# A change to a kernel

A Trainium2 kernel in raw Bass. Each change is traced through the code before it is run; then its result is given, and at the end why.

## The inputs

From the reference program:

~~~python
D_MODEL = 1024
BATCH = 1
SEQ = 256
DEPTH = 1
PLE_DIM = 256
EPS = 1e-6
SSD_HEADS = 16
SSD_HEAD_DIM = 64
SSD_INNER = SSD_HEADS * SSD_HEAD_DIM
SSD_GROUPS = 2
SSD_STATE = 64
SSD_CONV = 4
SSD_CHUNK = 128
SSD_CONV_CH = SSD_INNER + 2 * SSD_GROUPS * SSD_STATE
ATT_HEADS = 16
ATT_HEAD_DIM = 64
ATT_INNER = ATT_HEADS * ATT_HEAD_DIM
MOBA_BLOCK = 256
MOBA_TOPK = 3
MOBA_QCHUNK = 16
ROPE_THETA = 10000.0
IN_SPLITS = (SSD_INNER, SSD_CONV_CH, SSD_HEADS, ATT_INNER, ATT_INNER, ATT_INNER, D_MODEL, D_MODEL)
IN_WIDTH = 7440
N_GROUPS = 4
EXPERTS_PER_GROUP = 8
TOPK_IN_GROUP = 2
D_EXPERT = 256
CHUNK = 64
HEAD_SIZE = 64
D_RWKV = D_MODEL
N_RWKV_HEADS = D_RWKV // HEAD_SIZE
D_CONV = D_MODEL
CONV_WIDTH = 31
D_DECAY_LORA = 64
D_AAA_LORA = 64
D_GATE_LORA = 128
D_FF = 4 * D_MODEL
N_BRANCHES = 2
RMS_EPS = 1e-6
LN_EPS = 1e-5
GN_EPS = 64e-5
DECAY_OFFSET = 0.5
COL_RKV = 3 * D_RWKV
COL_GLU = 2 * D_CONV
COL_GATE = N_BRANCHES * D_MODEL
_drawn_inputs = setup_inputs
def setup_inputs(seed=0):
    out = dict(first_inputs(seed))
    for name, value in second_inputs(seed + 1).items():
        if name != "x":
            out[name + "_2"] = value
    return out
def setup_inputs(seed=0):
    import zlib
    import numpy as np
    out = dict(_drawn_inputs(seed))
    spreads = {}
    factors = {'b_router_group': 8.0,
     'b_router_expert': 3.037,
     'ple_norm_w': 5.988,
     'b_gate_2': 3.402,
     'aaa_a0_2': 4.016,
     'k_k_2': 47.617,
     'k_a_2': 3.591,
     'ln_x_g_2': 4.08,
     'ln_x_b_2': 8.0,
     'conv_b_2': 4.31,
     'conv_ln_g_2': 3.192,
     'conv_ln_b_2': 8.0,
     'norm_ff_g_2': 3.181}
    for name, (base, spread) in spreads.items():
        noise = np.random.default_rng([zlib.crc32(name.encode()), seed]).standard_normal(out[name].shape)
        drawn = base * np.exp(spread * noise) if base else spread * noise
        out[name] = __import__('jax').numpy.asarray(drawn.astype(out[name].dtype))
    for name, factor in factors.items():
        out[name] = (out[name] * factor).astype(out[name].dtype)
    return out
~~~

## The kernel

This version passes the check below. Parts that the changes do not touch are left out, as marked.

~~~python
import math
from contextlib import ExitStack
import numpy as np
import concourse.bass as bass
from concourse import mybir
F32 = mybir.dt.float32
F32R = mybir.dt.float32r
I32 = mybir.dt.int32
ALU = mybir.AluOpType
ACT = mybir.ActivationFunctionType
AX = mybir.AxisListType
ds = bass.ds
P = 128
SEQ = 256
NT = SEQ // P
D = 1024
KC = D // P
# ... lines 18 to 21 left out
TW = 512
# ... lines 23 to 27 left out
NH, DH = 16, 64
# ... lines 29 to 45 left out
Q_GATE = Q_PLE
Q_IN2 = Q_GATE + 8
# ... lines 48 to 58 left out
        at = sum(x.shape[1] for x in parts)
# ... lines 60 to 87 left out
class Order:
    def __init__(self, eng, sem):
        self.eng, self.sem, self.base, self.n = eng, sem, 0, 0
    def mark(self, ins):
        ins.then_inc(self.sem, 1)
        self.n += 1
    def settle(self):
        self.eng.wait_ge(self.sem, self.base + self.n)
# ... lines 96 to 107 left out
        self.sem, self.before = sem, before
    def at(self, n):
        return self.sem, self.before + n
# ... lines 111 to 133 left out
def build(nc, A, out):
    ctx = ExitStack()
    with ctx:
        def sb(name, shape, dt=F32):
            return ctx.enter_context(nc.sbuf_tensor(name, shape, dt))
        def sem(name):
            return ctx.enter_context(nc.semaphore(name))
# ... lines 141 to 145 left out
        mul = sb("mul", [P, 3, KC])
# ... lines 147 to 158 left out
        bank = [ctx.enter_context(nc.psum_tensor(f"bank{b}", [P, 512], F32)) for b in range(8)]
# ... lines 160 to 184 left out
        quarter_done = sem("quarter_done")
# ... lines 186 to 220 left out
        def split_low(eng, n, i=0, per=0, width=QF):
            s = n % RING
            eng.wait_ge(hi_ready, n + 1 + per * i)
            ins = (nc.vector if split_by_vector(n) else nc.gpsimd).tensor_tensor(
# ... lines 225 to 265 left out
        class Turn:
# ... lines 267 to 292 left out
            def act(self, act, used, chunks=range(KC)):
                wait_from(act, quarter_done, used)
                for k in chunks:
                    if k % 2 == 0:
                        act.wait_ge(*self.written(k // 2 + 1))
                    scale = 1.0 if self.gain is None else self.gain[:, k:k + 1]
                    nc.scalar.activation(self.hi[:, k, :], self.part(k), ACT.Copy if self.gain is None else ACT.Identity,
                                         scale=scale).then_inc(self.high, 1)
            def dve(self, dve, chunks=range(KC)):
                for k in chunks:
                    dve.wait_ge(self.high, self.chunks + 2 * (k // 2) + 2)
                    hi = self.hi[:, k, :].bitcast(F32)
                    if self.gain is None:
                        ins = nc.vector.tensor_tensor(self.lo[:, k, :], self.part(k), hi, ALU.subtract)
                    else:
                        ins = nc.vector.scalar_tensor_tensor(out=self.lo[:, k, :], in0=self.part(k),
# ... lines 309 to 320 left out
        class RmsNorm:
# ... lines 322 to 351 left out
            def dve(self, dve, order, gain=None):
                self.dve_factor(dve, order)
                for t in range(NT):
                    if gain is None:
                        ins = nc.vector.tensor_scalar(by_chunk(self.xn[:, t, :]), in_rows(self.src[:, t, :]),
                                                      self.stat[:, t:t + 1], None, ALU.mult)
                    else:
                        ins = nc.vector.scalar_tensor_tensor(out=self.src[:, t, :], in0=self.src[:, t, :],
# ... lines 360 to 509 left out
            def tile(p):
                if p - 2 >= EVAC1:
                    pe.wait_ge(rot_ready, NT * (p - 1 - EVAC1))
                elif p >= 2:
                    pe.wait_ge(evac_in, NT * (p - 1))
                for q in range(4):
                    if p == 0:
                        pe.wait_ge(*turn_a.done(2 * q + 2))
                    wide_quarter(pe, Q_IN + 4 * p + q, q, in_banks(p), t0h, t0l, COLUMNS1[p][1])
                    for part in within.get((p, q), ()):
                        part(pe)
                    if q == 2 and SUMS_AT <= p < SUMS_AT + 4:
                        pe_sums(pe, p - SUMS_AT)
                    if q == 3 and SUMS_AT < p <= SUMS_AT + 4:
                        pe_diagonal(pe, p - SUMS_AT - 1)
# ... lines 525 to 542 left out
        def act_in(act):
# ... lines 544 to 556 left out
            def evac(p):
                act.wait_ge(quarter_done, Q_IN + 4 * p + 4)
                if p == 0:
                    act.wait_ge(early_ready, 2)
                c, width = COLUMNS1[p]
                for t in range(NT):
                    nc.scalar.activation(proj[:, t, c:c + width], in_banks(p)[t][:, 0:width], ACT.Copy,
                                         scale=xfactor[:, t:t + 1]).then_inc(evac_in, 1)
# ... lines 565 to 662 left out
        def dve_ssd(dve, order):
# ... lines 664 to 699 left out
            for chunks in (range(8), range(8, XCH)):
                for w in range(4):
                    for c in chunks:
# ... lines 703 to 705 left out
                        else:
                            ins = nc.vector.scalar_tensor_tensor(out=convT[:, c, :] if w == 3 else partial1(c),
# ... lines 708 to 757 left out
            def differences(q):
                for t in range(NT):
                    dve.wait_ge(abc_done, 2 * q + t + 1)
                    wait_from(dve, mt_ready, 2 * (q - 1) + t + 1)
                    for h in range(4):
                        e = 4 * q + h
                        ins = nc.vector.tensor_scalar(dif[:, t, h, :], bank[6 + t][:, h * P:(h + 1) * P],
# ... lines 765 to 912 left out
        def dve_attention(dve, order):
# ... lines 914 to 951 left out
            for c in range(2):
# ... lines 953 to 963 left out
                dve.wait_ge(quarter_done, Q_OUT + 4 * c + 4)
# ... lines 965 to 971 left out
        def act_attention(act):
            def step(i):
                for z in range(4):
# ... lines 975 to 979 left out
                    nc.scalar.activation(sc[z][:, P:384], sc[z][:, P:384], ACT.Exp, bias=amax[:, z, 1:2],
                                         scale=DH ** -0.5, accum_out=asum[:, x, 1, h:h + 1]).then_inc(exped, 1)
# ... lines 982 to 1073 left out
        NG, EG = 4, 8
        JOBS = NG + 1
        xgf = lay(0, KC, P)
        pick = lay(1024, JOBS, NT, P)
        back = lay(2304, JOBS, NT, P)
        ysum = lay(3840, D)
# ... lines 1080 to 1120 left out
        silu_done, hid_ready, hid_turned, hid_high, hid_low = (
            sem(s) for s in ("silu_done", "hid_ready", "hid_turned", "hid_high", "hid_low"))
        ysum_ready, scattered, x_added = (sem(s) for s in ("ysum_ready", "scattered", "x_added"))
# ... lines 1124 to 1140 left out
        def sp_experts(sp):
            def block(E, m, i=0, per=0):
                if not (isinstance(E, int) and E == N_EXP - 1):
                    for q in range(4):
                        gu_loads(sp, m + q, E + 1, q, i, per)
                    m += 4
                for c in range(2):
                    down_load(sp, m + c, E, c, i, per)
            for q in range(4):
                gu_loads(sp, Q_MOE + q, 0, q)
            sp.wait_ge(quarter_done, Q_OUT + 1)
# ... lines 1152 to 1171 left out
        def act_router(act):
            act.wait_ge(router_loaded, 64)
            nc.scalar.activation(rwh[:, :, :], rw, ACT.Copy).then_inc(rw_high, 1)
# ... lines 1175 to 1190 left out
            for t in range(NT):
                nc.scalar.activation(by_chunk(xn[:, t, :]), in_rows(xres[:, t, :]), ACT.Copy,
                                     scale=stat[:, t:t + 1]).then_inc(norm_m.normed, 1)
# ... lines 1194 to 1204 left out
        def act_gather_half(act, b):
            act.wait_ge(xg_raw, b + 1)
            ready = half_high.sem if b == 0 else xg_high
            nc.scalar.activation(t0h[:, 4 * b:4 * b + 4, 0:P], xgf[:, 4 * b:4 * b + 4, :], ACT.Copy).then_inc(ready, 1)
# ... lines 1209 to 1260 left out
        def dve_router(dve, order):
# ... lines 1262 to 1276 left out
            def first_max(hot, val, top, tmp, rev, n, ready=None):
# ... lines 1278 to 1281 left out
                ins = nc.vector.tensor_tensor(hot, tmp, wide(r1[7], n), ALU.is_equal)
                if ready is None:
                    order.step(ins)
                else:
                    ins.then_inc(ready, 1)
# ... lines 1287 to 1298 left out
            def picks(jobs):
                for j in jobs:
                    for t in range(NT):
                        ins = nc.vector.tensor_scalar(pick[:, j, t, :], con("slot"), key[:, t, j:j + 1], None, ALU.is_equal)
                        if (j, t) != (jobs[-1], NT - 1):
                            order.mark(ins)
                ins.then_inc(picked, 1)
# ... lines 1306 to 1347 left out
            nc.vector.tensor_copy(comb.rearrange("p j e -> p (j e)"), bank[2][:, 16:16 + EG * JOBS]).then_inc(comb_ready, 1)
# ... lines 1349 to 1359 left out
        def dve_gather(dve, J, halves=range(2)):
# ... lines 1361 to 1366 left out
        def act_gather(act, J, par):
            act.wait_ge(xg_raw, 2 * J + 2)
            nc.scalar.activation(t0h[:, :, par * P:(par + 1) * P], xgf, ACT.Copy).then_inc(xg_high, 1)
# ... lines 1370 to 1373 left out
        def pe_experts(pe):
            pe.wait_ge(zeroed, 1)
            def gate_up(n, q, E, e_par, par, u, per):
                if q == 0:
                    pe.wait_ge(hid_ready, E + 1)
# ... lines 1379 to 1391 left out
                mm.then_inc(quarter_done, 1)
            def turn_hidden(E, e_par):
                pe.wait_ge(hid_ready, E + 3)
# ... lines 1395 to 1398 left out
            def down(n, c, E, e_par, u, per, first=False, last=False):
                if c == 0:
                    pe.wait_ge(hid_low, E + 1)
# ... lines 1402 to 1404 left out
                for h in range(2):
                    f = slice(512 * h, 512 * h + 512)
                    nc.tensor.matmul(bank[4 + h][:, :], hh, whi[:, s, f], start=first, stop=False, skip_group_check=True)
                    nc.tensor.matmul(bank[4 + h][:, :], hl, whi[:, s, f], start=False, stop=False, skip_group_check=True)
                wait_low(pe, n, u, per)
                for h in range(2):
# ... lines 1411 to 1421 stand in the diff
                if first and J:
                    pe.wait_ge(ysum_ready, 2 * J)
                for c in range(2):
                    down(m + c, c, E, b, i, per, first and c == 0, last and c == 1)
# ... lines 1426 to 1432 left out
            pe.wait_ge(back_ready, 1)
            for J in range(NG):
                n = first_of(J)
# ... lines 1436 to 1442 stand in the diff
                if J < NG - 1:
                    if J:
                        pe.wait_ge(x_added, 4 * J)
                    pe_gather(J + 1)
                block(J, EG * J + 6, 0, n + 36)
                if J < NG - 1:
                    pe.wait_ge(xg_low, J + 2)
                block(J, EG * J + 7, 1, n + 42, last=True)
# ... lines 1451 to 1453 left out
            pe_ple_unit(pe, 0, 1)
        def pe_scatter(pe, J):
            pe.wait_ge(ysum_ready, 2 * J)
# ... lines 1457 to 1472 stand in the diff
                nc.scalar.activation(sg[e_par], bank[e_par][:, 0:DE], ACT.Silu).then_inc(silu_done, 1)
            def high(E, e_par):
                act.wait_ge(hid_turned, E + 1)
                nc.scalar.activation(t1h[:, 2 * e_par:2 * e_par + 2, 0:P],
                                     bank[2][:, 0:2 * P].rearrange("p (c s) -> p c s", c=2),
                                     ACT.Copy).then_inc(hid_high, 1)
            def block(E, b, m, gate_quarter, i=0, per=0, gather=None):
                more = not (isinstance(E, int) and E == N_EXP - 1)
                early = 2 if isinstance(E, int) and E == 0 else 1
                if more:
                    for q in range(early):
                        split_high(act, m + q, i, per)
                silu(b, gate_quarter, i)
                if more:
                    for q in range(early, 4):
                        split_high(act, m + q, i, per)
                    m += 4
                if gather is not None:
                    act_gather(act, gather, gather % 2)
                high(E, b)
                for c in range(2):
                    split_high(act, m + c, i, per)
            for J in range(NG):
                n = first_of(J)
                block(EG * J, 0, n, n - 3 if J else n - 1)
# ... lines 1498 to 1503 left out
        def dve_experts(dve):
            def hidden(J, e, E, e_par):
                dve.wait_ge(silu_done, E + 1)
# ... lines 1507 to 1509 left out
            def low(E, e_par):
                dve.wait_ge(hid_high, E + 1)
# ... lines 1512 to 1515 left out
            def group_done(J):
                dve.wait_ge(quarter_done, first_of(J) + JOB - (4 if J == NG - 1 else 0))
                if J:
                    dve.wait_ge(x_added, 4 * J)
                for h in range(2):
                    nc.vector.tensor_copy(ysum[:, 512 * h:512 * h + 512], bank[4 + h][:, :]).then_inc(ysum_ready, 1)
            def block(J, e, b, m, i=0, per=0):
                E = EG * J + e
                more = not (isinstance(E, int) and E == N_EXP - 1)
                hidden(J, e, E, b)
                if more:
                    for q in range(2 if isinstance(E, int) and E == 0 else 0, 4):
                        split_low(dve, m + q, i, per)
                    m += 4
                if isinstance(e, int) and J:
                    if e == 0:
                        group_done(J - 1)
                    if e == 1:
                        dve_scatter(dve, J)
                if isinstance(e, int) and e == 6 and J < NG - 1:
                    dve_gather(dve, J + 1)
                low(E, b)
                for c in range(2):
                    split_low(dve, m + c, i, per)
# ... lines 1540 to 1558 left out
        def sp_overflow(sp):
            with sp.If(overflowing(sp) == 1):
# ... lines 1561 to 1564 left out
                with sp.Fori(0, EG) as e:
                    sp.wait_ge(ov["zeroed"], e + 1)
                    for j, name in enumerate(("w_exp_gate", "w_exp_up")):
                        v = A[name][0].rearrange("g e (p k) n -> p (g e) k n", k=KC)[:, ds(g * EG + e, 1), :, :]
                        sp.dma_start(over_gu[:, :, DE * j:DE * j + DE].unsqueeze(1), v).then_inc(ov["loaded"], 16)
                    v = A["w_exp_down"][0].rearrange("g e (p k) n -> p (g e) k n", k=2)[:, ds(g * EG + e, 1), :, :]
                    sp.dma_start(over_d.unsqueeze(1), v).then_inc(ov["loaded"], 16)
        def pe_overflow(pe):
            with pe.If(overflowing(pe) == 1):
                pe.wait_ge(ple_copied, 2)
                pe.wait_ge(x_added, 4 * NG)
# ... lines 1576 to 1595 left out
                pe.wait_ge(ov["zeroed"], EG + 1)
# ... lines 1597 to 1610 left out
        def dve_overflow(dve):
            with dve.If(overflowing(dve) == 1):
                dve.wait_ge(x_added, 4 * NG)
                dve_gather(dve, NG)
                dve_gather_low(dve, NG, 0)
                nc.vector.memset(ysum, 0.0).then_inc(ov["zeroed"], 1)
                with dve.Fori(0, EG) as e:
# ... lines 1618 to 1625 left out
                    nc.vector.tensor_tensor(ysum[:, 0:512], ysum[:, 0:512], bank[4][:, :], ALU.add).then_inc(ov["summed"], 1)
                    nc.vector.tensor_tensor(ysum[:, 512:D], ysum[:, 512:D], bank[5][:, :], ALU.add).then_inc(ov["zeroed"], 1)
                for z in range(4):
# ... lines 1629 to 1631 left out
                    nc.vector.tensor_tensor(o, o, bank[(3, 6, 7, 1)[z]][:, :], ALU.add).then_inc(ov["added"], 1)
                dve.wait_ge(ov["added"], 4)
            dve.wait_ge(x_added, 4 * NG)
# ... lines 1635 to 1638 left out
        turn_p = Turn(xres, chunk_gain("ple_norm_w"), ph, pl)
        norm_f = RmsNorm(xres, lay(12232, NT, D), factors[:, 4:8], 2, scales=False)
        norm_g = RmsNorm(xres, lay(4096, NT, D), factors[:, 8:12], scales=False)
# ... lines 1642 to 1647 stand in the diff
        g2 = carve(12272, D)
        kk_row = carve(13296, D)
        def lora_load(act, dst, src):
# ... lines 1651 to 1657 stand in the diff
                lora_load(act, dst[64:65, :], A[b])
            lora_load(act, g2, A["gate_g2_2"][0])
        def lora_third(act):
            lora_load(act, kk_row, row(A["k_k_2"][0], D))
            lora_load(act, gate_bias, A["b_gate_2"])
            taps = A["conv_w_2"][0].rearrange("w (k p) -> (w k) p", p=P)
            lora_load(act, rows2[:, 0, :], taps[0:P, :])
            lora_load(act, rows2[0:120, 1, :], taps[P:248, :])
            lora_load(act, rows2[120:128, 1, :], A["conv_b_2"][0].rearrange("(k p) -> k p", p=P))
# ... lines 1667 to 1684 left out
        def act_ple(act):
# ... lines 1686 to 1691 left out
            def gate(h):
                act.wait_ge(quarter_done, Q_GATE + 4 * h + 4)
                for t in range(NT):
                    nc.scalar.activation(sgate[:, t, 512 * h:512 * h + 512], bank[2 * h + t][:, :],
                                         ACT.Sigmoid, scale=norm_p.stat[:, t:t + 1]).then_inc(gated, 1)
# ... lines 1697 to 1724 left out
        glu = lay(6144, NT, 2 * D)
        gates = lay(10240, NT, 2 * D)
        hT = lay(0, KC, SEQ)
        lora_lerp = lay(2048, KC, SEQ)
# ... lines 1729 to 1738 left out
        lora_in = carve(6384, KC, SEQ)
# ... lines 1740 to 1748 left out
        evac2 = Again(evac_in, NT * EVAC1)
        lora_loaded = Again(router_loaded, 64)
        glu_ready = Again(y_gated, NT)
# ... lines 1752 to 1771 left out
        lora_act = Again(dt_exp, 2)
        lora_done = Again(cum_done, 1)
        lora_ready = Again(dec_ready, 2)
# ... lines 1775 to 1786 stand in the diff
                for q in range(4):
                    n = Q_IN2 + 4 * p + q
                    load(sp, n, [(pair_view(raw, n, TW), v[:, 2 * q:2 * q + 2, c * TW:(c + 1) * TW])])
            load_square(sp, Q_CONV, A["w_conv_proj_2"][0], order="(p k) n -> p k n")
            w = A["w_rwkv_proj_2"][0].rearrange("(k p) n -> p k n", k=KC)
            def rwkv(j):
                q, c = RWKV_TILES[j]
                load(sp, Q_RWKV + j, [(pair_view(raw, Q_RWKV + j, TW), w[:, 2 * q:2 * q + 2, c * TW:(c + 1) * TW])])
# ... lines 1795 to 1801 left out
            rwkv(5)
            sp.wait_ge(*heads_gated.at(5))
            rwkv(6)
# ... lines 1805 to 1811 stand in the diff
            return bank[6 + c % 4 // 2][:, (c % 2) * SEQ:(c % 2) * SEQ + SEQ]
        def pe_in2(pe):
            def turn_scales():
# ... lines 1815 to 1820 left out
                pe.wait_ge(*scale_row_ready.at(1))
                nc.tensor.matmul(bank[7][:, 0:SEQ], con("ones")[0:1, :], scale_row[:, 0:SEQ], start=True, stop=True
                                 ).then_inc(scales_turned.sem, 1)
# ... lines 1824 to 1829 stand in the diff
                for q in range(4):
                    if p >= GATES2 and q == 0:
                        pe.wait_ge(*lora_loaded.at(N_LORA))
                        f = slice((p - GATES2) * TW, (p - GATES2 + 1) * TW)
                        for t in range(NT):
                            nc.tensor.matmul(dst[t][:, :], scale_row[:, SEQ + t * P:SEQ + (t + 1) * P], gate_bias[:, f],
                                             start=True, stop=False)
                    if p == 0:
                        if q == 1:
                            turn_g.pe(pe, [(gate_used, 4)], (2, 3))
                        pe.wait_ge(*turn_g.done(2 * q + 2))
                    wide_quarter(pe, Q_IN2 + 4 * p + q, q, dst, t0h, t0l, begun=p >= GATES2)
                    if between is not None and q == 1:
                        between()
            def turn_u(half):
                pe.wait_ge(*glu_ready.at(2 * half + 2))
                for b in range(2):
                    for kk in range(2):
                        for t in range(NT):
                            c = (4 * half + 2 * b + kk) * P
                            tr = nc.tensor.transpose(bank[4 + b][:, kk * SEQ + t * P:kk * SEQ + (t + 1) * P],
                                                     glu[:, t, c:c + P], ident)
                    tr.then_inc(u_turned.sem, 1)
            def first_chunks():
                pe.wait_ge(*lora_loaded.at(N_LORA))
# ... lines 1855 to 1857 left out
                turn_u(0)
# ... lines 1859 to 1865 left out
            for j in range(2):
                c = slice(j * P, (j + 1) * P)
                for k in range(KC):
                    nc.tensor.matmul(lora_middle(j), lora_in[:, k, c], hT[:, k, :], start=k == 0, stop=False)
                for k in range(KC):
# ... lines 1871 to 1879 stand in the diff
                mid, w = ((dT, w2), (aT, a2))[j]
                pe.wait_ge(*(lora_ready.at(2 * z) if z else u_copied.at(4)))
                for h in range(2):
# ... lines 1883 to 1900 left out
        def act_in2(act):
# ... lines 1902 to 1904 left out
            split_high(act, Q_IN2 + 3)
            norm_f.act_root(act)
            lora_second(act)
# ... lines 1908 to 1916 stand in the diff
                act.dma_start(rowbuf[p % 2], row(A["mu_rkv_2"][0][(p - RKV2) * TW:(p - RKV2 + 1) * TW], TW)
                              ).then_inc(row_loaded[p % 2], 16)
            def evac(p):
                act.wait_ge(quarter_done, Q_IN2 + 4 * p + 4)
# ... lines 1921 to 1930 stand in the diff
                    for t in range(NT):
                        nc.scalar.activation(gates[:, t, f], bank[b + t][:, :], ACT.Sigmoid,
                                             scale=in2_scale[:, t:t + 1]).then_inc(evac2.sem, 1)
                else:
                    f = slice((p - RKV2) * TW, (p - RKV2 + 1) * TW)
                    wait_from(act, shift_done, NT * (p - RKV2 - 1))
                    act.wait_ge(row_used, NT * (p - RKV2 + 1))
                    s = shifted[p % 2]
                    act.dma_start(s[1:SPREAD + 1, :, :], rkv[0:SPREAD, :, f]).then_inc(shift_loaded[p % 2], 16)
                    act.dma_start(s[SPREAD + 1:P, :, :], rkv[SPREAD:P - 1, :, f]).then_inc(shift_loaded[p % 2], 16)
                    act.dma_start(s[0:1, 1, :], rkv[P - 1:P, 0, f]).then_inc(shift_loaded[p % 2], 16)
            for p in range(1, 13):
                for q in range(4 if p > 1 else 0):
# ... lines 1944 to 1950 stand in the diff
                    act.wait_ge(lora_mid, 2)
                    nc.scalar.activation(gT, lora_middle(1), ACT.Sigmoid).then_inc(lora_act.sem, 1)
                if 5 <= p < 9:
                    j, t = (p - 5) // 2, (p - 5) % 2
                    for h in range(2):
                        act.wait_ge(*lora_done.at(2 * (p - 5) + h + 1))
                        nc.scalar.activation((decay, gain_a)[j][:, t, 512 * h:512 * h + 512], bank[4 + h][:, :],
                                             ACT.Sigmoid).then_inc(lora_ready.sem, 1)
                if p == 9:
                    act.wait_ge(*state_decay_done.at(1))
                    nc.scalar.activation(sdec, bank[4][:, 0:KC], ACT.Exp, scale=-S_DECAY).then_inc(state_decay_ready.sem, 1)
                if p == 12:
                    act.wait_ge(shift_done, NT * (GATES2 - RKV2))
                    act.wait_ge(cs_done, 1)
                    cs = bank[4][:, 0:2 * P].rearrange("p (t s) -> p t s", t=NT)
                    nc.scalar.activation(FIRST[0], cs, ACT.Exp, scale=-S_DECAY).then_inc(pexp.sem, 1)
                    nc.scalar.activation(FIRST[2], cs, ACT.Exp, scale=S_DECAY).then_inc(pexp.sem, 1)
                    act.wait_ge(pdiff, 1)
                    nc.scalar.activation(FIRST[1], FIRST[1], ACT.Exp, scale=-S_DECAY).then_inc(pexp.sem, 1)
                    act.wait_ge(row_used, NT * (GATES2 - RKV2))
# ... lines 1971 to 1975 left out
            for q in range(52, 56):
                split_high(act, Q_IN2 + q)
            evac(12)
        def shift_out(dve, order, p):
            i, b = p - RKV2, 2 * (p % 2)
            f = slice(i * TW, (i + 1) * TW)
            dve.wait_ge(quarter_done, Q_IN2 + 4 * p + 4)
            dve.wait_ge(row_loaded[p % 2], 16 * (i // 2 + 1))
            for t in range(NT):
                nc.vector.scalar_tensor_tensor(out=rkv[:, t, f], in0=bank[b + t][:, :], scalar=in2_scale[:, t:t + 1],
                                               in1=rowbuf[p % 2], op0=ALU.mult, op1=ALU.mult).then_inc(row_used, 1)
            dve.wait_ge(row_used, NT * (i + 1))
            for t in range(NT):
                o = bank[b + t][:, :]
                order.mark(nc.vector.scalar_tensor_tensor(out=o, in0=o, scalar=in2_scale[:, t:t + 1], in1=rkv[:, t, f],
                                                          op0=ALU.mult, op1=ALU.subtract))
        def shift_in(dve, p):
            i, b = p - RKV2, 2 * (p % 2)
            f = slice(i * TW, (i + 1) * TW)
            dve.wait_ge(shift_loaded[p % 2], 48 * (i // 2 + 1))
            for t in range(NT):
                nc.vector.tensor_tensor(rkv[:, t, f], bank[b + t][:, :], shifted[p % 2][:, t, :], ALU.add
# ... lines 1998 to 2007 stand in the diff
            dve.wait_ge(*emb_loaded.at(48))
            for t in range(NT):
# ... lines 2010 to 2016 left out
            order.step(nc.vector.tensor_tensor(in2_scale, g_sum, f_inverse, ALU.mult))
            nc.vector.reciprocal(in2_inverse, in2_scale).then_inc(in2_factor.sem, 1)
# ... lines 2019 to 2023 left out
            order.mark(nc.vector.tensor_tensor(hT, t0h[:, :, :].bitcast(F32), t0l[:, :, :].bitcast(F32), ALU.add))
            dve.wait_ge(*scales_turned.at(1))
# ... lines 2026 to 2039 stand in the diff
            def copy_u(half):
                for b in range(2 * half, 2 * half + 2):
# ... lines 2042 to 2049 left out
            def convolve(at, steps):
                for z in range(at, min(at + steps, W2 * len(CONV_SETS))):
                    w = z % W2
                    if z == W2:
                        dve.wait_ge(*conv2_done.at(len(CONV_SETS[0])))
                    for c in CONV_SETS[z // W2]:
                        tap = taps2[:, w * K2 + c:w * K2 + c + 1]
                        if w == 0:
                            order.mark(nc.vector.tensor_scalar(partial(c), uT[:, c, 0:SEQ], tap,
                                                               taps2[:, 248 + c:249 + c], ALU.mult, ALU.add))
                        else:
                            ins = nc.vector.scalar_tensor_tensor(out=cvT[:, c, :] if w == W2 - 1 else partial(c),
                                                                 in0=uT[:, c, w:w + SEQ], scalar=tap,
                                                                 in1=partial(c), op0=ALU.mult, op1=ALU.add)
                            if w < W2 - 1:
                                order.mark(ins)
                            else:
                                ins.then_inc(conv2_done.sem, 1)
                    if w < W2 - 1:
                        order.settle()
# ... lines 2070 to 2080 stand in the diff
                shift_in(dve, p)
                at = convolve(at, CONV_NEXT[1])
            convolve(at, W2 * len(CONV_SETS))
# ... lines 2084 to 2099 left out
        def act_conv_sums(act):
            nc.scalar.activation(early[:, 8:9], ident[:, 0:1], ACT.Sqrt)
            for t in range(NT):
                for h in range(2):
                    act.wait_ge(*c_back.at(2 * t + h + 1))
                    nc.scalar.activation(ctok[:, t, 512 * h:512 * h + 512], bank[4 + 2 * t + h][:, :], ACT.Copy,
# ... lines 2106 to 2111 left out
        def act_conv_roots(act):
# ... lines 2113 to 2115 left out
            for t in range(NT):
                nc.scalar.activation(by_chunk(c_dev_sq[:, t, :]), in_rows(ctok[:, t, :]), ACT.Identity, bias=st2[:, 12 + t:13 + t],
                                     scale=st2[:, 10 + t:11 + t]).then_inc(c_normed.sem, 1)
            act.wait_ge(kk_squared, 1)
            nc.scalar.activation(kinv, kinv, ACT.Sqrt).then_inc(kk_root, 1)
        def act_conv(act):
            def high(b):
                act.wait_ge(*c_active.at(2 * b + 2))
                r = slice(2 * b, 2 * b + 2)
                nc.scalar.activation(conv_parts(b)[0][:, r, :], cvT[:, r, :], ACT.Copy).then_inc(c_high.sem, 1)
# ... lines 2126 to 2134 left out
            act.wait_ge(quarter_done, Q_CONV)
# ... lines 2136 to 2139 left out
        def dve_conv(dve, order):
# ... lines 2141 to 2144 left out
            dve.wait_ge(shift_done, NT * (GATES2 - RKV2))
# ... lines 2146 to 2182 left out
        HALF = [slice(64 * a, 64 * a + 64) for a in range(2)]
# ... lines 2184 to 2225 left out
        def pe_heads(pe):
# ... lines 2227 to 2245 left out
            def grams(p, c, units):
# ... lines 2247 to 2250 left out
                elif t:
                    pe.wait_ge(*evac2.at(NT * evicted(len(TILES2))))
# ... lines 2253 to 2418 left out
            def first():
# ... lines 2420 to 2438 left out
            def last():
# ... lines 2440 to 2478 left out
        def act_heads(act):
            def decays(p):
                act.wait_ge(cs_done, p + 1)
                cs = bank[4][:, 0:2 * P].rearrange("p (t s) -> p t s", t=NT)
                nc.scalar.activation(Rt, cs, ACT.Exp, scale=-S_DECAY).then_inc(pexp.sem, 1)
                nc.scalar.activation(Pi, cs, ACT.Exp, scale=S_DECAY).then_inc(pexp.sem, 1)
            def decays_before(p):
                act.wait_ge(pdiff, p + 1)
                nc.scalar.activation(At, At, ACT.Exp, scale=-S_DECAY).then_inc(pexp.sem, 1)
# ... lines 2488 to 2508 left out
            def copy_rest(p, t):
                act.wait_ge(*w_made.at(2 * p + t + 1))
                nc.scalar.mul(Wn[:, t, :], bank[6][:, 0:P], -1.0).then_inc(w_copied.sem, 1)
# ... lines 2512 to 2549 left out
            def first():
# ... lines 2551 to 2554 left out
                for t in range(NT):
                    nc.scalar.activation(gates[:, t, 3 * TW:4 * TW], bank[2 + t][:, :], ACT.Sigmoid,
                                         scale=in2_scale[:, t:t + 1]).then_inc(evac2.sem, 1)
# ... lines 2558 to 2565 left out
            def last():
# ... lines 2567 to 2594 left out
        def dve_heads(dve, order):
# ... lines 2596 to 2651 left out
            def mask(p, lev):
                for g in range(2):
                    dve.wait_ge(y_made, 2 * LEV * p + 2 * lev + g + 1)
                    y = bank[g][:, 0:P].rearrange("p (u s) -> p u s", u=2)
                    if lev == LEV - 1:
                        ins = nc.vector.tensor_copy(Ym[HALF[1], 2 * g:2 * g + 2, :], y[HALF[1]])
                    else:
                        ins = nc.vector.tensor_tensor((Xm if lev == 0 else Ym)[:, 2 * g:2 * g + 2, :], y,
# ... lines 2660 to 2750 left out
            def first():
# ... lines 2752 to 2824 left out
        def pe_out2(pe):
# ... lines 2826 to 2845 left out
            def first(n, q, j, blocks=range(4)):
# ... lines 2847 to 2909 left out
        def sp_ff(sp):
            v1 = A["w_ff1_2"][0].rearrange("(k p) n -> p k n", k=KC)
            v2 = A["w_ff2_2"][0].rearrange("(j c p) n -> p j c n", j=FF_J, c=4)
            def first(n, q, j, i=0, per=0):
# ... lines 2914 to 2926 left out
        def act_out2(act):
# ... lines 2928 to 2984 left out
            for t in range(NT):
# ... lines 2986 to 2993 left out
                nc.scalar.activation(xres[:, t, 0:TW], weighed[:, t, 0:TW], ACT.Copy,
                                     scale=last_stat[:, t, 0:1]).then_inc(scaled_left.sem, 1)
# ... lines 2996 to 3054 left out
        block = ctx.enter_context(nc.Block())
# ... lines 3056 to 3131 left out
~~~

## The check

Each version is built for the chip and then run in the instruction-level simulator with its race detector on. The run must end, and the outputs must be finite and agree with the reference within bounds. A version can fail by a data race, a semaphore race, a deadlock, NaN or inf, wrong values, a read of memory that it has not written, or a refusal by the build. The simulator fills memory that was never written with NaN and refuses most reads of bytes that still belong to an earlier tile.

## Change 1, to the kernel above

~~~diff
--- before.py
+++ after.py
@@ -1411,11 +1411,13 @@
                     mm = nc.tensor.matmul(bank[4 + h][:, :], hh, wlo[:, s, 512 * h:512 * h + 512], start=False, stop=last,
                                           skip_group_check=True)
                 mm.then_inc(quarter_done, 1)
-            def block(J, E, b, m, i=0, per=0, first=False, last=False):
+            def block(J, E, b, m, i=0, per=0, first=False, last=False, added=0):
                 for q in range(4):
                     if not (isinstance(E, int) and E == N_EXP - 1):
                         gate_up(m + q, q, E + 1, 1 - b, (J + last) % 2, i, per)
                     if q == 1:
+                        if added:
+                            pe.wait_ge(x_added, added)
                         turn_hidden(E, b)
                 if not (isinstance(E, int) and E == N_EXP - 1):
                     m += 4
@@ -1436,7 +1438,7 @@
                 block(J, EG * J, 0, n, first=True)
                 if J:
                     pe_scatter(pe, J)
-                block(J, EG * J + 1, 1, n + 6)
+                block(J, EG * J + 1, 1, n + 6, added=4 * J)
                 with pe.Fori(1, 3) as i:
                     for b in range(2):
                         block(J, EG * J + 2 * i + b, b, n + 6 * b, i, U)
@@ -1457,16 +1459,14 @@
             pe.wait_ge(xg_raw, 2 * min(J + 1, NG))
             for z in range(4):
                 t, h = z // 2, z % 2
-                if z == 3:
-                    pe.wait_ge(x_added, 4 * J - 3)
-                nc.tensor.matmul(bank[(3, 6, 7, 3)[z]][:, :], back[:, J - 1, t, :], ysum[:, 512 * h:512 * h + 512],
+                nc.tensor.matmul(bank[(3, 6, 7, 2)[z]][:, :], back[:, J - 1, t, :], ysum[:, 512 * h:512 * h + 512],
                                  start=True, stop=True).then_inc(scattered, 1)
         def dve_scatter(dve, J):
             for z in range(4):
                 t, h = z // 2, z % 2
                 dve.wait_ge(scattered, 4 * J + z - 3)
                 o = xres[:, t, 512 * h:512 * h + 512]
-                nc.vector.tensor_tensor(o, o, bank[(3, 6, 7, 3)[z]][:, :], ALU.add).then_inc(x_added, 1)
+                nc.vector.tensor_tensor(o, o, bank[(3, 6, 7, 2)[z]][:, :], ALU.add).then_inc(x_added, 1)
         def act_experts(act):
             def silu(e_par, n, u):
                 act.wait_ge(quarter_done, n + 1 + U * u)
@@ -1642,6 +1642,7 @@
         turn_g = Turn(xres, chunk_gain("norm_mix_g_2"), t0h, t0l)
         in2_scale, in2_inverse = factors[:, 12:14], factors[:, 14:16]
         lora_loaded = Again(router_loaded, 64)
+        lora_in_loaded, lora_lerped = sem("lora_in_loaded"), sem("lora_lerped")
         lora_in = carve(6384, KC, SEQ)
         w2, a2 = carve(8432, D), carve(9456, D)
         rows2 = carve(10992, 2, P)
@@ -1651,7 +1652,7 @@
             act.dma_start(dst, src).then_inc(lora_loaded.sem, 16)
         def lora_first(act):
             for c, name in ((slice(0, 64), "decay_w1_2"), (slice(64, P), "aaa_a1_2"), (slice(P, 2 * P), "gate_g1_2")):
-                lora_load(act, lora_in[:, :, c], A[name][0].rearrange("(k p) n -> p k n", k=KC))
+                act.dma_start(lora_in[:, :, c], A[name][0].rearrange("(k p) n -> p k n", k=KC)).then_inc(lora_in_loaded, 16)
         def lora_second(act):
             for dst, w, b in ((w2, "decay_w2_2", "decay_w0_2"), (a2, "aaa_a2_2", "aaa_a0_2")):
                 lora_load(act, dst[0:64, :], A[w][0])
@@ -1775,12 +1776,12 @@
         state_decay_done = Again(state_done, 1)
         state_decay_ready = Again(state_ready, 1)
         conv_gated = Again(ssd_merged, 4)
-        TILES2 = [6, 8, 7, 9] + list(range(6)) + list(range(10, 14))
+        TILES2 = [8, 6, 9, 7] + list(range(6)) + list(range(10, 14))
         RKV2, GATES2 = 4, 10
         CONV_SETS = ((0, 1, 2, 3), (4, 5, 6, 7))
-        CONV_FIRST, CONV_NEXT = (12, 8, 4), (3, 2)
+        CONV_FIRST, CONV_NEXT = (10, 3, 7, 2), (3, 2)
         def evicted(tiles):
-            return min(tiles, RKV2) + max(tiles - GATES2, 0)
+            return (min(tiles, RKV2) + 1) // 2 + max(tiles - GATES2, 0)
         def sp_in2(sp):
             v = A["w_in_2"][0].rearrange("(k p) n -> p k n", k=KC)
             for p, c in enumerate(TILES2):
@@ -1805,7 +1806,7 @@
             rwkv(7)
             load_square(sp, Q_OUT2, A["w_out_2"][0])
         RWKV_TILES = [(q, c) for q in range(4) for c in range(2)]
-        N_LORA = 16 * 13
+        N_LORA = 16 * 10
         def lora_middle(j, r=slice(0, P)):
             return bank[4 + j][r, 0:SEQ]
         def partial(c):
@@ -1824,6 +1825,8 @@
             def tile(p, between=None):
                 if RKV2 <= p - 2 < GATES2:
                     pe.wait_ge(shift_done, NT * (p - 1 - RKV2))
+                elif p in (3, 5):
+                    pe.wait_ge(*glu_ready.at(p - 1))
                 elif p >= 2:
                     pe.wait_ge(*evac2.at(NT * evicted(p - 1)))
                 dst = bank[2 * (p % 2):2 * (p % 2) + 2]
@@ -1871,9 +1874,10 @@
                     mm = nc.tensor.matmul(lora_middle(j)[:, 1:SEQ], lora_lerp[:, k, c], hT[:, k, 0:SEQ - 1], start=False,
                                           stop=k == KC - 1)
                 mm.then_inc(lora_mid, 1)
-            tile(4)
-            pe.wait_ge(*lora_act.at(3))
-            turn_u(1)
+            def second_chunks():
+                pe.wait_ge(*lora_act.at(3))
+                turn_u(1)
+            tile(4, second_chunks)
             pe.wait_ge(lora_ones, 2)
             for z in range(4):
                 j, t = z // 2, z % 2
@@ -1908,9 +1912,18 @@
             split_high(act, Q_IN2 + 4)
             norm_g.act_squares(act, 0, lambda t: weighed_ready.at(t + 1))
             split_high(act, Q_IN2 + 5)
+            def lerp(j):
+                c = (slice(0, 64), slice(64, P), slice(P, 2 * P))[j]
+                for k in range(KC):
+                    ins = nc.scalar.activation(lora_lerp[:, k, c], lora_in[:, k, c], ACT.Copy, scale=mul[:, j, k:k + 1])
+                ins.then_inc(lora_lerped, 1)
+            act.wait_ge(lora_in_loaded, 48)
+            lerp(0)
+            lerp(1)
             norm_g.act_root(act)
             split_high(act, Q_IN2 + 6)
             lora_third(act)
+            lerp(2)
             split_high(act, Q_IN2 + 7)
             def mu_load(p):
                 wait_from(act, row_used, NT * (p - RKV2 - 1))
@@ -1921,10 +1934,10 @@
                 if p == 0:
                     act.wait_ge(*in2_factor.at(1))
                 b = 2 * (p % 2)
-                if p < RKV2:
-                    f = slice((p // 2) * TW + (p % 2) * D, (p // 2) * TW + (p % 2) * D + TW)
+                if p < RKV2 and p % 2 == 0:
+                    f = slice((p // 2) * TW + D, (p // 2) * TW + D + TW)
                     for t in range(NT):
-                        nc.scalar.activation(glu[:, t, f], bank[b + t][:, :], ACT.Sigmoid if p % 2 else ACT.Copy,
+                        nc.scalar.activation(glu[:, t, f], bank[b + t][:, :], ACT.Sigmoid,
                                              scale=in2_scale[:, t:t + 1]).then_inc(evac2.sem, 1)
                 elif p >= GATES2:
                     f = slice((p - GATES2) * TW, (p - GATES2 + 1) * TW)
@@ -1944,7 +1957,8 @@
                     split_high(act, Q_IN2 + 4 * p + q)
                 if RKV2 <= p < GATES2:
                     mu_load(p)
-                evac(p - 1)
+                if p not in (2, 4):
+                    evac(p - 1)
                 if p == 4:
                     act.wait_ge(lora_mid, 1)
                     nc.scalar.activation(dT[0:64, :], lora_middle(0, slice(0, 64)), ACT.Tanh).then_inc(lora_act.sem, 1)
@@ -1998,10 +2012,12 @@
                                         ).then_inc(shift_done, 1)
         def dve_in2(dve, order):
             def gate_glu(j):
-                dve.wait_ge(*evac2.at(NT * (2 * j + 2)))
+                dve.wait_ge(*evac2.at(NT * (j + 1)))
+                dve.wait_ge(quarter_done, Q_IN2 + 8 * j + 8)
                 f, g = slice(j * TW, (j + 1) * TW), slice(D + j * TW, D + (j + 1) * TW)
                 for t in range(NT):
-                    nc.vector.tensor_tensor(glu[:, t, f], glu[:, t, f], glu[:, t, g], ALU.mult).then_inc(glu_ready.sem, 1)
+                    nc.vector.scalar_tensor_tensor(out=glu[:, t, f], in0=bank[2 + t][:, :], scalar=in2_scale[:, t:t + 1],
+                                                   in1=glu[:, t, g], op0=ALU.mult, op1=ALU.mult).then_inc(glu_ready.sem, 1)
             norm_f.dve_mean(dve, order)
             turn_g.dve(dve, range(4, 8))
             dve.wait_ge(*turn_g.written())
@@ -2026,14 +2042,9 @@
             nc.vector.tensor_copy(scale_row, bank[7][0:1, :]).then_inc(scale_row_ready.sem, 1)
             for buf in (dT, aT):
                 nc.vector.memset(buf[64:65, :], 1.0).then_inc(lora_ones, 1)
-            dve.wait_ge(*lora_loaded.at(N_LORA))
-            for j, c in enumerate((slice(0, 64), slice(64, P), slice(P, 2 * P))):
-                if j == 2:
-                    gate_glu(0)
-                order.mark(nc.vector.tensor_tensor(lora_lerp[:, :, c], lora_in[:, :, c],
-                                                   mul[:, j, :].unsqueeze(2).to_broadcast([P, KC, c.stop - c.start]), ALU.mult))
-            order.settle()
+            dve.wait_ge(lora_lerped, 3)
             nc.vector.tensor_tensor(lora_in, lora_in, lora_lerp, ALU.subtract).then_inc(xw_ready, 1)
+            gate_glu(0)
             dve.wait_ge(*scales_turned.at(2))
             nc.vector.tensor_tensor(hT, hT, bank[7][:, 0:SEQ].unsqueeze(1).to_broadcast([P, KC, SEQ]), ALU.mult
                                     ).then_inc(xw_ready, 1)
@@ -2070,11 +2081,12 @@
                 return at + steps
             at = convolve(0, CONV_FIRST[0])
             gate_glu(1)
+            at = convolve(at, CONV_FIRST[1])
             dve.wait_ge(lora_mid, 1)
             nc.vector.tensor_copy(aT[0:64, :], lora_middle(0, slice(64, P))).then_inc(lora_act.sem, 1)
-            at = convolve(at, CONV_FIRST[1])
+            at = convolve(at, CONV_FIRST[2])
             copy_u(1)
-            at = convolve(at, CONV_FIRST[2])
+            at = convolve(at, CONV_FIRST[3])
             for p in range(RKV2, GATES2):
                 shift_out(dve, order, p)
                 at = convolve(at, CONV_NEXT[0])
~~~

### Trace

1. Hunks in order.
   - PE expert `block` gains `added`, which waits on `x_added` before `turn_hidden`. The e=1 block passes `4*J`.
   - `pe_scatter`/`dve_scatter` move z=3 from bank 3 to bank 2 and drop the `4*J-3` wait.
   - New semaphores `lora_in_loaded` and `lora_lerped`; `lora_first` counts on the first. `N_LORA` goes from 16*13 to 16*10.
   - `TILES2` becomes [8, 6, 9, 7, ...]; `evicted` and `CONV_FIRST` change. `tile` waits on `glu_ready` for p = 3 and 5.
   - `turn_u(1)` moves inside tile 4.
   - ACT computes `lora_lerp`. ACT evacuates only p = 0 and 2 of the first four tiles.
   - `gate_glu` reads banks 2 and 3 directly. The DVE lerp loop and its `settle` go.
   - DVE convolution steps are re-cut.

2. Bank 2 before the scatter. Among its other users in the experts is `turn_hidden`, read by ACT `high` (`bank[2][:, 0:2 * P]`). For J=1 the block E=8 runs first. Its `down` waits `hid_low, E + 1`, and DVE `low` starts with `wait_ge(hid_high, E + 1)`. So `high(8)` has finished before `pe_scatter(1)` writes bank 2. The same holds for J=4 after E=31.

3. Bank 2 after the scatter. Block E=9 writes bank 2 at `turn_hidden`, now behind `wait_ge(x_added, 4)`. The four adds of `dve_scatter(1)` give exactly 4; for J=3 the value is 12 = 4*3. J=0 passes 0 and skips the wait, and no scatter exists there. Every z has its own bank (3, 6, 7, 2), so the dropped wait protected only the reuse of bank 3. Bank 2 closes in the loop.

4. Can the new PE wait deadlock? DVE at e=1 runs `hidden`, the four `split_low`s, then `dve_scatter`, and only then `low`. ACT issues `silu` and all `split_high`s before `high`, so `high` blocking on `hid_turned` holds nothing that the scatter needs. The splits need ring slots. In the passing code PE was stopped before quarter m while DVE had to get through m+3, so the ring already allowed that. PE now runs m and m+1 before stopping, which asks for less. No cycle.

5. After the last scatter PE goes to `pe_ple_unit(pe, 0, 1)`, whose banks are left out. The PLE gate's `bank[2 * h + t]` does use bank 2, but its product takes the turned `xres` (`turn_p`), so it likely comes after the adds. The unit itself remains unseen.

6. Load counts. `lora_second` issues two per matrix pair and one `g2`: 5. `lora_third` issues `kk_row`, `gate_bias`, two taps and one bias: 5. The sum is 10, so 160 is right. The three `lora_first` loads give 48 on `lora_in_loaded`, which ACT waits for in full. DVE lost its own `N_LORA` wait. PE still takes it in `first_chunks`, and DVE later waits on PE's `u_turned`, so loaded rows such as `kk_row` stay ordered.

7. ACT lerp. `nc.scalar.activation(..., ACT.Copy, scale=mul[:, j, k:k + 1])` has a [P,1] scale, which the Trainium skill lists as a legal pointer operand, and it computes the old product. Each `lerp` increments after its eighth activation; ACT is strict FIFO. DVE waits for 3 before it overwrites `lora_in`, so both the ACT reads and the product are complete. PE reads both arrays after `xw_ready`.
   - `lora_lerp` at `lay(2048...)` overlaps `pick`, `back` and `ysum`. ACT writes it after waiting on `weighed_ready` for both tiles, downstream of the expert adds.
   - The writer of `mul` is not printed, so the verdict cannot rest on a fault there.

8. The removed `order.settle()` raises a real question: `hT` is written by `order.mark(nc.vector.tensor_tensor(hT, ...))` and later read by `tensor_tensor(hT, hT, bank[7]...)`. The Trainium skill's vector page says the DRAIN after every DVE op does not make a same-engine read-after-write safe. The remaining chain is this: `hT` add, then copy into `scale_row` with `scale_row_ready`; PE waits `scale_row_ready.at(1)`, and that matmul gives the second `scales_turned`; DVE waits `scales_turned.at(2)` before reading `hT`. The copy comes later on the strictly FIFO Vector queue, and the two memsets, the subtract and both `gate_glu` operations also intervene. The wait reaches back past the add, so this read is ordered.

9. Tile columns. p=0 is column tile 8, the gate for j=0; p=1 is tile 6, its value. p=2 and 3 are 9 and 7. `evac(0)` writes offset D with sigmoid, `evac(2)` D+512. `gate_glu(0)` waits evac2 2 and quarter Q_IN2+8, the end of p=1; `gate_glu(1)` waits 4 and Q_IN2+16. Odd tiles use banks 2 and 3, as `bank[2 + t]` reads. The operation has one PSUM tensor, one SBUF tensor and an SBUF scalar: legal. The value is bank*in2_scale*sigmoid, unchanged.

10. Bank reuse and counts.
    - p=2 needs `evicted(1)`=1, hence 2; p=4 needs `evicted(3)`=2, hence 4.
    - p=3 waits `glu_ready` 2 and p=5 waits 4, covering the DVE reads.
    - p=12 needs `evicted(11)`=3, hence 6: four earlier plus p=10. p=13 needs 8.
    - `evicted(14)`=6, hence 12 = 4+8.
    - The ACT loop skips `evac(1)` and `evac(3)` through `p not in (2, 4)`.

11. Deadlock around `gate_glu(0)`. It needs tile 1, whose splits +4 to +7 ACT issues before its loop, with `lerp(2)` ahead of +7. The lerps wait only on DMA. Tile 3 then waits for DVE, which has everything it needs by tile 1. No loop.

12. `second_chunks` stops PE after q=1 of tile 4 for `lora_act` 3. ACT at p=4 needs splits 16 to 19, at most quarter 15 with a ring of four, then `lora_mid`, issued before tile 4. DVE does 10 convolution steps, `gate_glu(1)` (tile 3 done), 3 steps, the `aT` copy, 7 steps, then `copy_u(1)`. The three `lora_act` reads clear banks 4 and 5 before `turn_u(1)` overwrites them, and `u_copied.at(4)` still guards the next matmuls.

13. Convolution: 10+3+7+2 = 22, plus 6*5 = 52, and the final call finishes to 62. Set 1 begins at z=31, after `copy_u(1)` at z=20.

14. Forecast: no printed line leaves a fault open. The riskiest new access is the `hT` multiply without its settle, closed by `dve.wait_ge(*scales_turned.at(2))` through `scale_row_ready`. Residual doubt lies in unseen lines: the writer of `mul`, the banks of the PLE unit and the semaphore total. The version should pass.

Verdict before the run: it passes the check (chance of passing: 75 in 100).

### Result

The version passed the check.

## Why change 1 passed

A near version failed with a data race:

~~~text
PsumBankConflict: PSUM bank conflict (core 0): DVE READ(bank2) and the earlier PE WRITE(bank2) both use PSUM bank 2, partitions 0-31, and nothing orders them: the earlier instruction is PE instruction #1832 and engine DVE is only synchronized with PE instructions through #1818.
Prior Instruction I-9204 :  PE Matmult out=[dt.float32@bank2_set+128:[[512, 128], [1, 128]]] in=[dt.float32@const_set:[[1774, 128], [1, 128]], dt.float32@proj_set+5633:[[14880, 128], [2, 128]]] start_tensor_calc=True stop_tensor_calc=True is_transpose=True tile_size=(128, 128) tile_position=(0, 0)  update:S[hid_turned]++1
[cut]
~~~

From that version to this one:

~~~diff
--- before.py
+++ after.py
@@ -1412,9 +1412,11 @@
                                           skip_group_check=True)
                 mm.then_inc(quarter_done, 1)
-            def block(J, E, b, m, i=0, per=0, first=False, last=False):
+            def block(J, E, b, m, i=0, per=0, first=False, last=False, added=0):
                 for q in range(4):
                     if not (isinstance(E, int) and E == N_EXP - 1):
                         gate_up(m + q, q, E + 1, 1 - b, (J + last) % 2, i, per)
                     if q == 1:
+                        if added:
+                            pe.wait_ge(x_added, added)
                         turn_hidden(E, b)
                 if not (isinstance(E, int) and E == N_EXP - 1):
@@ -1437,5 +1439,5 @@
                 if J:
                     pe_scatter(pe, J)
-                block(J, EG * J + 1, 1, n + 6)
+                block(J, EG * J + 1, 1, n + 6, added=4 * J)
                 with pe.Fori(1, 3) as i:
                     for b in range(2):
~~~

The place most easily broken is PSUM bank 2, which change 1 gives to the fourth scatter product: `bank[(3, 6, 7, 2)[z]]`. `turn_hidden` of the next expert writes the same bank, and ACT reads it in `high`.

The line that keeps it right is `pe.wait_ge(x_added, added)` before `turn_hidden`, with `added=4 * J` in the block of expert `EG * J + 1`. The four adds of `dve_scatter(dve, J)` bring `x_added` to exactly 4J, so the last DVE read of bank 2 is finished before the transpose writes it.

The near version differs only in lacking that wait and its argument. Its message shows the result: a PE transpose with `update:S[hid_turned]++1` writes bank 2, and a DVE read of bank 2 is not ordered with it. DVE knew PE only through the scatter matmul (likely #1818), while the transpose is #1832. The DVE instruction is not named; it is likely the z=3 add.

The rule is in the message and in the Trainium skill's PSUM page: two engines on the same bank and quadrant must be ordered. On the other side, `high` of expert `EG * J` has read bank 2 before the scatter, because `down` waits on `hid_low`, which follows `hid_high`.

On a chip. No chip run of this version is shown, and a pass in the simulator leaves that open.

The trace in hindsight. The forecast was right, and steps 2 and 3 decided it: 4J adds, one bank for each z, and the wait before `turn_hidden`. The near run confirms step 3.

Step 14 ranks wrongly: "The riskiest new access is the `hT` multiply without its settle". The near version shows bank 2 to be the riskier place, already closed in step 3.

Step 4 says that ACT issues "all `split_high`s before `high`". That is false: the two down splits of each block, `for c in range(2): split_high(act, m + c, i, per)`, come after `high(E, b)`. Its conclusion stands, because `dve_scatter` needs only the four gate and up splits that come before `high`.

Recounted and sound: 160 for `N_LORA`, 48 for `lora_in_loaded`, 22, 52 and 62 convolution steps, `evac2` waits of 2, 4, 6 and 8.

Steps 5, 7 and 14 leave the PLE unit's banks and the writer of `mul` to unseen lines, and step 12 assumes "a ring of four"; the pass settles these for the simulator only.

To carry over. When a PSUM result is moved to another bank to drop a wait, list that bank's next writer on the same queue and check that it waits for the last reader's count or for one that follows it.
